# A change to a kernel

A Trainium2 kernel in Tile. Each change is traced through the code before it is run; then its result is given, and at the end why.

## The inputs

From the reference program:

~~~python
D_MODEL = 1024
BATCH = 1
SEQ = 1024
DEPTH = 1
GRID_W = 64
CTX_LEN = 256
EPS = 1e-6
GLA_HEADS = 4
GLA_DK = D_MODEL // (2 * GLA_HEADS)
GLA_DV = D_MODEL // GLA_HEADS
GLA_WIDTH = GLA_HEADS * GLA_DV
GLA_RANK = 16
GLA_TAU = 16.0
GLA_CHUNK = 64
DIFF_DK = 64
DIFF_DV = 2 * DIFF_DK
DIFF_HEADS = D_MODEL // DIFF_DV
DIFF_WIDTH = DIFF_HEADS * DIFF_DV
Q_BLOCK = 128
ROPE_BASE = 10000.0
ROPE_AXIS_DIM = DIFF_DK // 2
IN_SIZES = (GLA_HEADS * GLA_DK, GLA_HEADS * GLA_DK, GLA_WIDTH, GLA_WIDTH, 2 * GLA_RANK,
            DIFF_HEADS * 2 * DIFF_DK, DIFF_HEADS * 2 * DIFF_DK, DIFF_WIDTH, DIFF_WIDTH,
            D_MODEL, D_MODEL)
IN_WIDTH = sum(IN_SIZES)
kernel_name = 'hybrid_gla_diffattn_gated_parallel_block'
_drawn_inputs = setup_inputs
def setup_inputs(seed: int = 0) -> dict:
    key = jax.random.key(seed)
    ks = jax.random.split(key, 17)
    nrm = lambda k, shape, s: jax.random.normal(k, shape, jnp.float32) * s
    return {
        'x': nrm(ks[0], (BATCH, SEQ, D_MODEL), 1.0),
        'c': nrm(ks[1], (BATCH, D_MODEL), 1.0),
        'ctx': nrm(ks[2], (BATCH, CTX_LEN, D_MODEL), 1.0),
        'c_ctx': nrm(ks[3], (D_MODEL,), 1.0),
        'w_ada': nrm(ks[4], (DEPTH, D_MODEL, 3 * D_MODEL), D_MODEL ** -0.5),
        'b_ada': nrm(ks[5], (DEPTH, 3 * D_MODEL), 0.02),
        'w_in': nrm(ks[6], (DEPTH, D_MODEL, IN_WIDTH), D_MODEL ** -0.5),
        'gla_w_decay': nrm(ks[7], (DEPTH, 2, GLA_RANK, GLA_HEADS * GLA_DK), GLA_RANK ** -0.5),
        'gla_b_decay': nrm(ks[8], (DEPTH, 2, GLA_HEADS * GLA_DK), 0.1),
        'gla_norm': 1.0 + nrm(ks[9], (DEPTH, GLA_DV), 0.02),
        'diff_q_norm': 1.0 + nrm(ks[10], (DEPTH, DIFF_DK), 0.02),
        'diff_k_norm': 1.0 + nrm(ks[11], (DEPTH, DIFF_DK), 0.02),
        'diff_lambda': nrm(ks[12], (DEPTH, 4, DIFF_DK), 0.1),
        'diff_norm': 1.0 + nrm(ks[13], (DEPTH, DIFF_DV), 0.02),
        'w_br_gla': nrm(ks[14], (DEPTH, GLA_WIDTH, D_MODEL), GLA_WIDTH ** -0.5),
        'w_br_diff': nrm(ks[15], (DEPTH, DIFF_WIDTH, D_MODEL), DIFF_WIDTH ** -0.5),
        'w_out': nrm(ks[16], (DEPTH, D_MODEL, D_MODEL), D_MODEL ** -0.5),
    }
def setup_inputs(seed=0):
    import zlib
    import numpy as np
    out = dict(_drawn_inputs(seed))
    spreads = {}
    factors = {'ctx': 2.682,
     'gla_b_decay': 4.365,
     'gla_norm': 8.0,
     'diff_q_norm': 8.0,
     'diff_k_norm': 8.0,
     'diff_lambda': 8.0,
     'diff_norm': 8.0}
    for name, (base, spread) in spreads.items():
        noise = np.random.default_rng([zlib.crc32(name.encode()), seed]).standard_normal(out[name].shape)
        drawn = base * np.exp(spread * noise) if base else spread * noise
        out[name] = __import__('jax').numpy.asarray(drawn.astype(out[name].dtype))
    for name, factor in factors.items():
        out[name] = (out[name] * factor).astype(out[name].dtype)
    return out
~~~

## The kernel

This version passes the check below. Parts that the changes do not touch are left out, as marked.

~~~python
import numpy as np
import concourse.bass as bass
import concourse.tile as tile
from concourse import mybir
from concourse.masks import make_identity
F32 = mybir.dt.float32
BF16 = mybir.dt.bfloat16
F32R = mybir.dt.float32r
AF = mybir.ActivationFunctionType
ALU = mybir.AluOpType
AX = mybir.AxisListType
PSUM = bass.MemoryType.PSUM
DRAM = bass.MemoryType.DRAM
P = 128
D = 1024
S = 1024
CTX = 256
T = S + CTX
NK = D // P
EPS = 1e-6
C_GQ, C_GK, C_GV, C_GG, C_LR = 0, 512, 1024, 2048, 3072
C_DQ, C_DK, C_DV, C_DG, C_MG, C_MD = 3104, 4128, 5152, 6176, 7200, 8224
class Hybrid:
    def __init__(self, tc, nc, a, out):
        self.tc, self.nc, self.a, self.out = tc, nc, a, out
# ... lines 26 to 34 stand in the diff
    def dram(self, name, shape, dt=F32):
        return self.dp.tile(shape, dt, tag=name, name=name)
    def dma(self, dst, src):
        if dst.dtype != F32:
            dst = dst.bitcast(F32)
        if src.dtype != F32:
            src = src.bitcast(F32)
        self.nc.sync.dma_start(dst, src)
    def split_from_psum(self, src, hi, lo):
# ... lines 44 to 53 stand in the diff
            tc.tile_pool(name="cst", bufs=1) as self.cp,
            tc.tile_pool(name="sb", bufs=1) as self.sb,
# ... lines 56 to 72 stand in the diff
        self.d_q = [d(f"d_q{h}", [P, S]) for h in range(4)]
        self.d_k = [d(f"d_k{h}", [P, T]) for h in range(4)]
        self.d_la = [[d(f"d_la{r}{h}", [P, T]) for h in range(4)] for r in range(2)]
        self.d_v = [d(f"d_v{h}", [T, 256]) for h in range(4)]
        self.d_gg = [d(f"d_gg{h}", [S, 256]) for h in range(4)]
        self.d_aT = [[d(f"d_aT{j}{i}", [P, S]) for i in range(8)] for j in range(2)]
        self.d_bT = [[d(f"d_bT{j}{i}", [P, S]) for i in range(8)] for j in range(2)]
        self.d_qT = [[d(f"d_qT{j}{i}", [P, S]) for i in range(8)] for j in range(2)]
        self.d_kT = [[d(f"d_kT{j}{i}", [P, T]) for i in range(8)] for j in range(2)]
        self.d_dv = [[d(f"d_dv{j}{i}", [T, P]) for i in range(8)] for j in range(2)]
        self.d_dg = [d(f"d_dg{i}", [S, P]) for i in range(8)]
        self.d_m = [[d(f"d_m{j}{i}", [P, S]) for i in range(8)] for j in range(2)]
    def consts(self):
        nc, a = self.nc, self.a
        self.ident = self.c("ident", [P, P])
# ... lines 88 to 94 stand in the diff
        self.dma(self.rows[0:8], a["c"].rearrange("o (r p) -> (o r) p", p=P))
        self.dma(self.rows[8:16], a["c_ctx"].rearrange("(r p) -> r p", p=P))
        self.dma(self.rows[16:24], a["gla_b_decay"][0].rearrange("e (r p) -> (e r) p", p=P))
        self.dma(self.rows[24:40], a["b_ada"][0, 0:2048].rearrange("(r p) -> r p", p=P))
        th = self.c("th", [16, P])
        nc.scalar.activation(th, self.rows[0:16], AF.Tanh, scale=0.5)
        nc.vector.tensor_scalar(th, th, 1.0, 0.5, ALU.add, ALU.mult)
        nc.vector.tensor_tensor(self.rows[0:16], self.rows[0:16], th, ALU.mult)
        pt = self.ps("tp", [P, 40])
        nc.tensor.transpose(pt, self.rows, self.ident[:40, :40])
        self.col = self.c("col", [P, 40])
        nc.vector.tensor_copy(self.col, pt)
# ... lines 107 to 113 stand in the diff
            xt = self.t("g5", [P, D])
            src = a["x"][0, i * P:(i + 1) * P] if i < 8 else a["ctx"][0, (i - 8) * P:(i - 7) * P]
            self.dma(xt, src)
# ... lines 117 to 135 stand in the diff
            ctx = half == 2
            n = 256 if ctx else 512
            idx = [8, 9] if ctx else [4 * half + j for j in range(4)]
            pt = self.ps("tp", [P, 512])
            for j, i in enumerate(idx):
                nc.tensor.transpose(pt[:, j * P:(j + 1) * P], xs[i][:, k * P:(k + 1) * P], self.ident)
            s = 1 if ctx else 0
            v = self.t("k1" if ctx else "w", [P, n])
            nc.scalar.activation(v, pt[:, :n], AF.Identity, bias=self.shsc[:, k, s:s + 1],
                                 scale=self.shsc[:, 8 + k, s:s + 1])
            hi = self.t("k1" if ctx else "h", [P, n], F32R)
            lo = self.t("k1" if ctx else "h", [P, n], F32R)
            nc.gpsimd.tensor_scalar(hi, v, 1.0, 0.0, ALU.mult, ALU.add)
            nc.vector.tensor_tensor(lo, v, hi.bitcast(F32), ALU.subtract)
            if ctx:
# ... lines 151 to 165 stand in the diff
            xload(i)
            xnorm(i)
        for k in range(NK):
            hblock(k, 2)
        for i in order[6:]:
            xload(i)
            xnorm(i)
        for k in range(NK):
            hblock(k, 1)
    def tables(self):
        nc, a = self.nc, self.a
        def bc(ap, n):
            return ap.unsqueeze(0).to_broadcast([P, n])
        g = self.c("gains", [P, 2, 2, 64])
        for i, nm in enumerate(("diff_q_norm", "diff_k_norm")):
            self.dma(g[:, i, 0], bc(a[nm][0], 64))
            gr = g[:, i, 1].rearrange("p (x h e) -> p x h e", h=2, e=16)
            sr = a[nm][0].rearrange("(x h e) -> x h e", h=2, e=16)
            for hh in range(2):
                self.dma(gr[:, :, hh, :], sr[:, 1 - hh, :].unsqueeze(0).to_broadcast([P, 2, 16]))
        self.gains = g
        self.rope = []
# ... lines 188 to 194 stand in the diff
            self.rope.append(tb)
        self.ggla = self.c("ggla", [P, 256])
        self.dma(self.ggla, bc(a["gla_norm"][0], 256))
        nc.gpsimd.tensor_scalar(self.ggla, self.ggla, 0.5, 0.0, ALU.mult, ALU.add)
        self.gdif = self.c("gdif", [P, P])
        self.dma(self.gdif, bc(a["diff_norm"][0], P))
        nc.gpsimd.tensor_scalar(self.gdif, self.gdif, 1.0 - self.LAM_INIT, 0.5, ALU.mult, ALU.mult)
        lp = self.c("lp", [P, 4, 64])
        self.dma(lp, a["diff_lambda"][0].unsqueeze(0).to_broadcast([P, 4, 64]))
        lm = self.c("lm", [P, 2, 64])
        nc.vector.tensor_tensor(lm, lp[:, 0::2], lp[:, 1::2], ALU.mult)
        ls = self.c("ls", [P, 2])
        nc.vector.tensor_reduce(ls, lm, AX.X, ALU.add)
        nc.scalar.activation(ls, ls, AF.Exp)
        self.nlam = self.c("nlam", [P, 1])
# ... lines 210 to 224 stand in the diff
                ls.append(lo)
        return hs, ls
    def mm3(self, out, sh, sl, mh, ml, first, last):
        nc = self.nc
        nc.tensor.matmul(out, sh, mh, start=first, stop=False)
        nc.tensor.matmul(out, sh, ml, start=False, stop=False)
        nc.tensor.matmul(out, sl, mh, start=False, stop=last)
# ... lines 232 to 235 left out
    def hm(self, j, k, half):
        return self.hc[j][k] if half == 2 else self.hx[j][k][half]
    def job_nat(self, w, tiles, post):
        wh, wl = w
        for i in tiles:
            pm = self.ps("mm", [P, 512])
            for k in range(NK):
                self.mm3(pm, self.hs(0, k, i), self.hs(1, k, i), wh[k], wl[k], k == 0, k == NK - 1)
            post(i, pm)
            yield
    def job_tr(self, w, halves, post):
        wh, wl = w
        for s in range(4):
            for half in halves:
                n = 256 if half == 2 else 512
                pm = self.ps("mm", [P, 512])
                for k in range(NK):
                    self.mm3(pm[:, :n], wh[k][:, s * P:(s + 1) * P], wl[k][:, s * P:(s + 1) * P],
                             self.hm(0, k, half), self.hm(1, k, half), k == 0, k == NK - 1)
                post(s, half, pm[:, :n])
                yield
# ... lines 257 to 260 left out
    def hspan(half):
        return (0, 256) if half == 2 else (CTX + half * 512, 512)
    def phase_a(self):
        self.win = self.a["w_in"][0]
        self.job_lr()
        allt = list(range(8)) + [8, 9]
# ... lines 267 to 303 stand in the diff
            pass
    def job_lr(self):
        nc, a = self.nc, self.a
        raw = self.t("p", [P, NK, 32])
        self.dma(raw, self.win[:, C_LR:C_LR + 32].rearrange("(k p) c -> p k c", p=P))
        wh = self.t("g5", [P, NK, 96], F32R)
        wl = self.t("g5", [P, NK, 96], F32R)
        for r in range(3):
            nc.scalar.activation(wh[:, :, r * 32:(r + 1) * 32], raw, AF.Copy)
# ... lines 313 to 321 left out
        dws = self.t("g5", [96, 1024], F32R)
        nc.scalar.activation(dws, dw, AF.Copy)
        nc.vector.tensor_tensor(dws[64:96], dw[64:96], dws[64:96].bitcast(F32), ALU.subtract)
        lrs = self.t("g5", [96, T], F32R)
        for half in range(3):
            o, n = self.hspan(half)
            pm = self.ps("mm", [P, 512])
            for k in range(NK):
                self.mm3(pm[:96, :n], wh[:, k, :], wl[:, k, :], self.hm(0, k, half), self.hm(1, k, half),
                         k == 0, k == NK - 1)
# ... lines 332 to 337 stand in the diff
                for h in (2 * hh, 2 * hh + 1):
                    bcol = self.col[:, 16 + e * 4 + h:17 + e * 4 + h]
                    et = self.t("g5", [P, T])
# ... lines 341 to 347 stand in the diff
                        nc.vector.tensor_scalar(mt[:, o:o + n], pm[:, :n], bcol, 0.0, ALU.add, ALU.min)
                    nc.vector.scalar_tensor_tensor(et, mt, 2.0, et, ALU.mult, ALU.subtract)
# ... lines 350 to 359 stand in the diff
        self.nc.scalar.activation(st, pm, AF.Copy)
        self.dma(self.d_k[s][:, o:o + n], st)
    def post_gq(self, s, half, pm):
        st = self.t("p", [P, 512])
        self.nc.scalar.activation(st, pm, AF.Copy, scale=float(P) ** -0.5)
        self.dma(self.d_q[s][:, half * 512:(half + 1) * 512], st)
    def post_gv(self, c, i, pm):
        st = self.t("p", [P, 512])
        self.nc.scalar.activation(st, pm, AF.Copy)
        o = self.tok(i)
        for j in range(2):
            self.dma(self.d_v[2 * c + j][o:o + P], st[:, j * 256:(j + 1) * 256])
    def post_dv(self, c, i, pm):
        hi = self.t("p", [P, 512], F32R)
        lo = self.t("p", [P, 512], F32R)
        self.split_from_psum(pm, hi, lo)
        o = self.tok(i)
        for j in range(4):
            self.dma(self.d_dv[0][4 * c + j][o:o + P], hi[:, j * P:(j + 1) * P])
# ... lines 379 to 408 stand in the diff
            nc.tensor.transpose(pt[:, j * P:(j + 1) * P], rf[:, j * P:(j + 1) * P], self.ident)
        hi = self.t("p", [P, 512], F32R)
        lo = self.t("p", [P, 512], F32R)
        self.split_from_psum(pt, hi, lo)
        dst = self.d_kT if isk else self.d_qT
        o = self.tok(i) if isk else i * P
        for j in range(4):
            self.dma(dst[0][4 * c + j][:, o:o + P], hi[:, j * P:(j + 1) * P])
            self.dma(dst[1][4 * c + j][:, o:o + P], lo[:, j * P:(j + 1) * P])
    def post_gate(self, dif, c, i, pm):
        nc = self.nc
        th = self.t("p", [P, 512])
        nc.scalar.activation(th, pm, AF.Tanh, scale=0.5)
        nc.vector.scalar_tensor_tensor(th, th, 1.0, pm, ALU.add, ALU.mult)
        w = P if dif else 256
        g = self.gdif if dif else self.ggla
        n = 512 // w
        tv = th.rearrange("p (n w) -> p n w", w=w)
        nc.gpsimd.tensor_tensor(tv, tv, g.unsqueeze(1).to_broadcast([P, n, w]), ALU.mult)
        dst = self.d_dg if dif else self.d_gg
        for j in range(n):
            self.dma(dst[n * c + j][i * P:(i + 1) * P], tv[:, j])
    def post_m(self, dif, c, s, half, pm):
        st = self.t("p", [P, 512])
        self.nc.scalar.activation(st, pm, AF.Tanh, scale=0.5)
        self.dma(self.d_m[dif][4 * c + s][:, half * 512:(half + 1) * 512], st)
    def gla_head(self, h):
# ... lines 436 to 445 left out
        tb = self.t("sm", [P, 10, 1])
# ... lines 447 to 453 left out
        cf = cf2.rearrange("p (c t) -> p c t", t=P)
# ... lines 455 to 461 left out
        def kstate(g, arg):
# ... lines 463 to 465 left out
            pt = self.ps("gt", [P, 2, P])
            for j in range(2):
                nc.tensor.transpose(pt[:, j], e[:, j], self.ident)
            kt = self.t("k1", [P, 2, P])
# ... lines 470 to 472 left out
            pu = self.ps("gt", [P, 256])
# ... lines 474 to 479 left out
        sb = {}
        st = None
        for g in (0, 4, 3, 2, 1):
            v = vload(g)
            kt = kstate(g, eb[:, 2 * g:2 * g + 2])
            for j in (1, 0):
# ... lines 486 to 490 left out
                st = upd(st, kt, v, j, db[:, c:c + 1], self.t("k1", [P, 256]))
            yield
        stf = None
        for g in range(5):
# ... lines 495 to 547 left out
            for j in range(2):
                c = 2 * g + j
                psc = self.ps("gs", [P, 2, 2, 64])
# ... lines 551 to 554 left out
                sc = self.t("k1", [P, 2, P])
# ... lines 556 to 561 left out
                po = self.ps("go", [P, 256])
# ... lines 563 to 567 left out
                gt = self.t("k1", [P, 256])
                r0 = (c - 2) * P
                self.dma(gt, self.d_gg[h][r0:r0 + P])
                sq = self.t("k1", [P, 256])
                ss = self.t("sm", [P, 1])
                nc.scalar.activation(sq, po, AF.Square, accum_out=ss)
                nc.gpsimd.tensor_scalar(ss, ss, 1.0 / 256, EPS, ALU.mult, ALU.add)
                nc.gpsimd.tensor_tensor(ss, ss, self.nhalf[:, 0:1], ALU.pow)
                nc.vector.scalar_tensor_tensor(sq, po, ss, gt, ALU.mult, ALU.mult)
                pt = self.ps("tp", [P, 2, P])
                for x in range(2):
                    nc.tensor.transpose(pt[:, x], sq[:, x * P:(x + 1) * P], self.ident)
                hi = self.t("k1", [P, 2, P], F32R)
                lo = self.t("k1", [P, 2, P], F32R)
                self.split_from_psum(pt, hi, lo)
                for x in range(2):
# ... lines 584 to 648 stand in the diff
        aT = []
        for kp in range(5):
            pt = self.ps("b1", [P, 2, 256])
            for b in range(2):
# ... lines 653 to 660 stand in the diff
    def att_av(self, r, aT):
        nc = self.nc
        po = self.ps("b1", [P, 256])
        for kt in range(10):
# ... lines 665 to 671 stand in the diff
        nc = self.nc
# ... lines 673 to 679 stand in the diff
            nc.scalar.activation(oo[:, x], pt[:, x], AF.Square, accum_out=ss[:, x:x + 1])
            nc.gpsimd.tensor_tensor(z2[:, x:x + 1], zs[x][:, 0:1], zs[x][:, 0:1], ALU.mult)
        nc.gpsimd.tensor_scalar(ss, ss, 1.0 / P, 0.0, ALU.mult, ALU.add)
        nc.gpsimd.tensor_scalar(z2, z2, EPS, 0.0, ALU.mult, ALU.add)
# ... lines 684 to 713 stand in the diff
        self.att_fin(r, hd, pr, ot, [a0[1], a1[1]])
    def phase_c(self):
# ... lines 716 to 725 stand in the diff
                                  .rearrange("(k p) c -> p k c", p=P))
                for j in range(2):
                    k = 2 * kk + j
                    nc.tensor.matmul(pm, cb[:, k], raw[:, j], start=(k == 0), stop=(k == 7))
            gs = gb[:, c * 512:(c + 1) * 512]
            nc.vector.tensor_tensor(gs, pm, gs, ALU.add)
            nc.gpsimd.tensor_scalar(gs, gs, 0.5, 0.0, ALU.mult, ALU.add)
        wbr = (a["w_br_gla"][0], a["w_br_diff"][0])
        wout = a["w_out"][0]
        steps = []
        for half in range(2):
            for c in range(2):
                for j in range(2):
                    steps.append(("br", half, c, j))
            for c in range(2):
# ... lines 741 to 747 stand in the diff
            for i in range(8):
                pr = []
                for x in range(2):
                    tt = self.t("h", [P, 512], F32R)
                    self.dma(tt, src[j][x][i][:, half * 512:(half + 1) * 512])
                    pr.append(tt)
                r.append(pr)
# ... lines 755 to 759 left out
        y = {}
        for n, (kind, half, c, j) in enumerate(steps):
            nxt = None
            for s in range(4):
                if s == 1 and n + 1 < len(steps):
# ... lines 765 to 803 stand in the diff
            if kind == "br" and half == 0 and c == 1:
                act[j, 1] = ldact(j, 1)
            w = nxt
_INS = ["x", "c", "ctx", "c_ctx", "w_ada", "b_ada", "w_in", "gla_w_decay", "gla_b_decay", "gla_norm",
# ... lines 808 to 816 left out
def kernel(**inputs):
    import concourse.bacc as bacc
    from concourse.bass_utils import run_bass_kernel_spmd
    nc = bacc.Bacc("TRN2", target_bir_lowering=False, num_devices=1)
    arrays, aps = {}, {}
    for name in _INS + ["rope"]:
        arr = _rope_tables() if name == "rope" else np.ascontiguousarray(inputs[name])
        arrays[f"in_{name}"] = arr
        aps[name] = nc.dram_tensor(f"in_{name}", arr.shape, mybir.dt.from_np(arr.dtype), kind="ExternalInput").ap()
    out = nc.dram_tensor("out_dram", (1, S, D), F32, kind="ExternalOutput").ap()
    with tile.TileContext(nc) as tc:
        Hybrid(tc, nc, aps, out).build()
    r = run_bass_kernel_spmd(nc, [arrays], core_ids=[0])
    return r.results[0]["out_dram"]
~~~

## The check

Each version is built for the chip and then run in the instruction-level simulator with its race detector on. The run must end, and the outputs must be finite and agree with the reference within bounds. A version can fail by a data race, a semaphore race, a deadlock, NaN or inf, wrong values, a read of memory that it has not written, or a refusal by the build. The simulator fills memory that was never written with NaN and refuses most reads of bytes that still belong to an earlier tile. Tile gives a tile its slot at its first write; tiles of one tag take their slots in the order in which the code first writes them, while other ready work may be reordered; a deadlock over slots is found when the kernel is built. The race detector takes semaphore waits and drains, with what follows from them, as order. Queue order serves between TensorE's matmuls and transposes, except in the row-tile case below; on another engine it does not order a compute instruction's write after an earlier compute instruction's read, whatever the distance. It also counts as data races, when nothing orders them, two engines on one PSUM bank and 32-partition quadrant, reads included; two matmuls from different row tiles of one tiling mode into one bank and quadrant; and two Pool instructions in which different Q7 cores both read or both write the same 16 partitions, the cores being counted from each operand's start partition. A wait on an engine's compute instruction covers its earlier compute instructions. Most reads of SBUF or PSUM bytes last written under another tensor's name are refused, padding included.

## Change 1, to the kernel above

~~~diff
--- before.py
+++ after.py
@@ -26,9 +26,9 @@
         self.n = 0
     def t(self, tag, shape, dt=F32):
         self.n += 1
-        return self.sb.tile(shape, dt, tag=tag, name=f"{tag}_{self.n}", bufs=self.BUFS[tag])
-    def c(self, name, shape, dt=F32):
-        return self.cp.tile(shape, dt, tag=name, name=name)
+        return getattr(self, self.HOME[tag]).tile(shape, dt, tag=tag, name=f"{tag}_{self.n}", bufs=self.BUFS[tag])
+    def c(self, name, shape, dt=F32, pool=None):
+        return (pool or self.cp).tile(shape, dt, tag=name, name=name)
     def ps(self, tag, shape, dt=F32):
         self.n += 1
         return self.pp.tile(shape, dt, tag=tag, name=f"{tag}_{self.n}", bufs=self.PBUFS[tag])
@@ -44,10 +44,22 @@
         nc = self.nc
         nc.scalar.activation(hi, src, AF.Copy)
         nc.vector.tensor_tensor(lo, src, hi.bitcast(F32), ALU.subtract)
-    BUFS = dict(h=32, k1=24, w=20, raw=3, p=8, g5=6, sm=24)
-    PBUFS_A = dict(mm=3, tp=2, gs=1, go=1, gt=1)
-    PBUFS_B = dict(s3=2, b1=2)
-    PBUFS_C = dict(mm=6)
+    BUFS = dict(
+        h=32, raw=3, sm=24,
+        w=20, p=8, k1=24, g5=6,
+        kqv=20, wt=4, e5=5, at=12, b1k=8,
+        y=5, yy=16, wc=24, o=8,
+    )
+    PBUFS = dict(mm=3, tp=2, gs=1, go=1, gt=1, s5=1, b1=2, mb=1, mc=6)
+    HOME = {}
+    for _t in ("h", "raw", "sm"):
+        HOME[_t] = "sb"
+    for _t in ("w", "p", "k1", "g5"):
+        HOME[_t] = "sbA"
+    for _t in ("kqv", "wt", "e5", "at", "b1k"):
+        HOME[_t] = "sbB"
+    for _t in ("y", "yy", "wc", "o"):
+        HOME[_t] = "sbC"
     def build(self):
         tc = self.tc
         with (
@@ -56,17 +68,23 @@
             tc.tile_pool(name="dr", bufs=1, space=DRAM) as self.dp,
         ):
             self.scratch()
-            with tc.tile_pool(name="psA", bufs=1, space=PSUM) as self.pp:
-                self.PBUFS = self.PBUFS_A
+            with (
+                tc.tile_pool(name="sbA", bufs=1) as self.sbA,
+                tc.tile_pool(name="psA", bufs=1, space=PSUM) as self.pp,
+            ):
                 self.consts()
                 self.prologue()
                 self.tables()
                 self.phase_a()
-            with tc.tile_pool(name="psB", bufs=1, space=PSUM) as self.pp:
-                self.PBUFS = self.PBUFS_B
+            with (
+                tc.tile_pool(name="sbB", bufs=1) as self.sbB,
+                tc.tile_pool(name="psB", bufs=1, space=PSUM) as self.pp,
+            ):
                 self.phase_b()
-            with tc.tile_pool(name="psC", bufs=1, space=PSUM) as self.pp:
-                self.PBUFS = self.PBUFS_C
+            with (
+                tc.tile_pool(name="sbC", bufs=1) as self.sbC,
+                tc.tile_pool(name="psC", bufs=1, space=PSUM) as self.pp,
+            ):
                 self.phase_c()
     def scratch(self):
         d = self.dram
@@ -88,7 +106,7 @@
         make_identity(nc, self.ident)
         self.nhalf = self.c("nhalf", [P, 8])
         nc.gpsimd.memset(self.nhalf, -0.5)
-        self.mask = self.c("mask", [P, T], BF16)
+        self.mask = self.c("mask", [P, T], BF16, self.sbA)
         nc.gpsimd.memset(self.mask, 1.0)
         nc.gpsimd.memset(self.mask[:, 0:T:P], 0.0)
         self.rows = self.c("rows", [40, P])
@@ -107,7 +125,6 @@
     def prologue(self):
         nc, a = self.nc, self.a
         wada = a["w_ada"][0]
-        pa = self.ps("gs", [P, 16, 2])
         xs = [None] * 10
         order = [0, 1, 2, 3, 8, 9, 4, 5, 6, 7]
         def xload(i):
@@ -117,19 +134,34 @@
             xs[i] = xt
         def xnorm(i):
             xt = xs[i]
-            sq = self.t("raw", [P, D])
+            sq = self.t("p", [P, D], BF16)
             ss = self.t("sm", [P, 1])
             nc.scalar.activation(sq, xt, AF.Square, accum_out=ss)
             nc.gpsimd.tensor_scalar(ss, ss, 1.0 / D, EPS, ALU.mult, ALU.add)
             nc.gpsimd.tensor_tensor(ss, ss, self.nhalf[:, 0:1], ALU.pow)
             nc.vector.tensor_scalar(xt, xt, ss, None, ALU.mult)
+        pa = [self.ps(tg, [2, 512]) for tg in ("mm", "mm", "gs", "go")]
+        for k in range(NK):
+            if k % 2 == 0:
+                xload(order[k // 2])
+            wt = [self.t("w", [P, 2, 256]) for _ in range(4)]
+            for m in range(4):
+                self.dma(wt[m], wada[k * P:(k + 1) * P, m * 512:(m + 1) * 512].rearrange("p (a b) -> p a b", a=2))
+            for m in range(4):
+                nc.tensor.matmul(pa[m], self.col[:, k:k + 9:8], wt[m].rearrange("p a b -> p (a b)"),
+                                 start=(k == 0), stop=(k == NK - 1))
+        for i in order[:4]:
+            xnorm(i)
         self.shsc = self.c("shsc", [P, 16, 2])
-        def ada(m):
-            wt = self.t("raw", [P, NK, P])
-            self.dma(wt, wada[:, m * P:(m + 1) * P].rearrange("(k p) c -> p k c", p=P))
-            for k in range(NK):
-                nc.tensor.matmul(pa[:, m, :], wt[:, k, :], self.col[:, k:k + 9:8],
-                                 start=(k == 0), stop=(k == NK - 1))
+        pt = self.ps("gt", [P, 16, 2])
+        for m in range(4):
+            md = self.t("p", [2, 512])
+            nc.scalar.activation(md, pa[m], AF.Copy)
+            for x in range(4):
+                nc.tensor.transpose(pt[:, 4 * m + x], md[:, x * P:(x + 1) * P], self.ident[:2, :2])
+        bb = self.col[:, 24:40].unsqueeze(2).to_broadcast([P, 16, 2])
+        nc.vector.tensor_tensor(self.shsc, pt, bb, ALU.add)
+        nc.vector.tensor_scalar(self.shsc[:, 8:16], self.shsc[:, 8:16], 1.0, None, ALU.add)
         self.hx = [[[None] * 2 for _ in range(NK)] for _ in range(2)]
         self.hc = [[None] * NK for _ in range(2)]
         def hblock(k, half):
@@ -151,15 +183,6 @@
                 self.hc[0][k], self.hc[1][k] = hi, lo
             else:
                 self.hx[0][k][half], self.hx[1][k][half] = hi, lo
-        for i in order[:4]:
-            xload(i)
-            xnorm(i)
-        for m in range(16):
-            ada(m // 2 + 8 * (m % 2))
-        b = self.col[:, 24:40]
-        bb = b.unsqueeze(2).to_broadcast([P, 16, 2])
-        nc.vector.tensor_tensor(self.shsc, pa, bb, ALU.add)
-        nc.vector.tensor_scalar(self.shsc[:, 8:16], self.shsc[:, 8:16], 1.0, None, ALU.add)
         for k in range(NK):
             hblock(k, 0)
         for i in order[4:6]:
@@ -188,7 +211,7 @@
         cs = self.t("g5", [P, 2, 8, 64])
         self.dma(cs, a["rope"].rearrange("c (i p) e -> p c i e", p=P))
         for i in range(2):
-            tb = self.c(f"rope{i}", [P, 2, 8, 64])
+            tb = self.c(f"rope{i}", [P, 2, 8, 64], F32, self.sbA)
             for j in range(2):
                 nc.gpsimd.tensor_tensor(tb[:, j], cs[:, j],
                                         g[:, i, j].unsqueeze(1).to_broadcast([P, 8, 64]), ALU.mult)
@@ -210,15 +233,15 @@
         nc.vector.tensor_tensor(self.nlam, ls[:, 1:2], ls[:, 0:1], ALU.subtract)
         nc.vector.tensor_scalar(self.nlam, self.nlam, self.LAM_INIT, None, ALU.subtract)
     LAM_INIT = 0.8 - 0.6 * float(np.exp(-0.3 * 0))
-    def wload(self, src, c0, n=512):
+    def wload(self, src, c0, tag="w", n=512):
         nc = self.nc
         hs, ls = [], []
         for kk in range(NK // 2):
             raw = self.t("raw", [P, 2, n])
             self.dma(raw, src[kk * 256:(kk + 1) * 256, c0:c0 + n].rearrange("(k p) c -> p k c", p=P))
             for j in range(2):
-                hi = self.t("w", [P, n], F32R)
-                lo = self.t("w", [P, n], F32R)
+                hi = self.t(tag, [P, n], F32R)
+                lo = self.t(tag, [P, n], F32R)
                 nc.scalar.activation(hi, raw[:, j], AF.Copy)
                 nc.vector.tensor_tensor(lo, raw[:, j], hi.bitcast(F32), ALU.subtract)
                 hs.append(hi)
@@ -267,37 +290,36 @@
         jobs = []
         def add(c0, mk):
             jobs.append((c0, mk))
-        add(C_GK, lambda w: self.job_tr(w, [0, 1, 2], self.post_gk))
-        for c in range(2):
-            add(C_GV + c * 512, lambda w, c=c: self.job_nat(w, allt, lambda i, pm: self.post_gv(c, i, pm)))
-        for c in range(2):
-            add(C_DK + c * 512, lambda w, c=c: self.job_nat(w, allt, lambda i, pm: self.post_qk(1, c, i, pm)))
-        for c in range(2):
-            add(C_DV + c * 512, lambda w, c=c: self.job_nat(w, allt, lambda i, pm: self.post_dv(c, i, pm)))
-        n_pre = len(jobs) + 3
+        def nat(c0, tiles, post):
+            for c in range(2):
+                yield c0 + c * 512, lambda w, c=c: self.job_nat(w, tiles, lambda i, pm: post(c, i, pm))
         x8 = list(range(8))
-        add(C_GQ, lambda w: self.job_tr(w, [0, 1], self.post_gq))
-        for c in range(2):
-            add(C_GG + c * 512, lambda w, c=c: self.job_nat(w, x8, lambda i, pm: self.post_gate(0, c, i, pm)))
-        for c in range(2):
-            add(C_DQ + c * 512, lambda w, c=c: self.job_nat(w, x8, lambda i, pm: self.post_qk(0, c, i, pm)))
-        for c in range(2):
-            add(C_DG + c * 512, lambda w, c=c: self.job_nat(w, x8, lambda i, pm: self.post_gate(1, c, i, pm)))
-        for c in range(2):
-            add(C_MG + c * 512, lambda w, c=c: self.job_tr(w, [0, 1], lambda s, h, pm: self.post_m(0, c, s, h, pm)))
-        for c in range(2):
-            add(C_MD + c * 512, lambda w, c=c: self.job_tr(w, [0, 1], lambda s, h, pm: self.post_m(1, c, s, h, pm)))
+        dk = list(nat(C_DK, allt, lambda c, i, pm: self.post_qk(1, c, i, pm)))
+        dv = list(nat(C_DV, allt, self.post_dv))
+        gv = list(nat(C_GV, allt, self.post_gv))
+        gg = list(nat(C_GG, x8, lambda c, i, pm: self.post_gate(0, c, i, pm)))
+        dq = list(nat(C_DQ, x8, lambda c, i, pm: self.post_qk(0, c, i, pm)))
+        dg = list(nat(C_DG, x8, lambda c, i, pm: self.post_gate(1, c, i, pm)))
+        gk = (C_GK, lambda w: self.job_tr(w, [0, 2, 1], self.post_gk))
+        gq = (C_GQ, lambda w: self.job_tr(w, [0, 1], self.post_gq))
+        jobs = [gk, dk[0], dv[0], dk[1], dv[1], gv[0], gv[1], gq, gg[0], gg[1], dq[0], dg[0], dq[1], dg[1]]
+        n_gla = 9
         def gla_all():
             for h in range(4):
                 yield from self.gla_head(h)
         gla = gla_all()
+        la = self.job_la()
         w = self.wload(self.win, jobs[0][0])
+        self.job_lr()
         for n, (c0, mk) in enumerate(jobs):
             nxt = None
             for step, _ in enumerate(mk(w)):
                 if step == 2 and n + 1 < len(jobs):
                     nxt = self.wload(self.win, jobs[n + 1][0])
-                if n >= n_pre:
+                if n < 2:
+                    next(la, None)
+                if n >= n_gla:
+                    next(gla, None)
                     next(gla, None)
             w = nxt
         for _ in gla:
@@ -332,6 +354,10 @@
             dst = lrs[:, o:o + n]
             nc.scalar.activation(dst, pm[:96, :n], AF.Copy)
             nc.vector.tensor_tensor(dst[32:64], pm[32:64, :n], dst[32:64].bitcast(F32), ALU.subtract)
+        self.lr = (dws, lrs)
+    def job_la(self):
+        nc = self.nc
+        dws, lrs = self.lr
         for e in range(2):
             for hh in range(2):
                 ex, mn = [], []
@@ -341,7 +367,7 @@
                     mt = self.t("g5", [P, T])
                     for half in range(3):
                         o, n = self.hspan(half)
-                        pm = self.ps("mm", [P, 512])
+                        pm = self.ps(("gs", "go", "gt")[half], [P, 512])
                         nc.tensor.matmul(pm[:, :n], dws[:, (e * 4 + h) * P:(e * 4 + h + 1) * P], lrs[:, o:o + n],
                                          start=True, stop=True)
                         nc.scalar.activation(et[:, o:o + n], pm[:, :n], AF.Identity, bias=bcol)
@@ -350,10 +376,12 @@
                     nc.scalar.activation(et, et, AF.Exp)
                     ex.append(et)
                     mn.append(mt)
+                    yield
                 for j in range(2):
                     nc.scalar.activation(ex[j], ex[j], AF.Ln, bias=1.0)
                     nc.vector.tensor_tensor(mn[j], mn[j], ex[j], ALU.subtract)
                     self.dma(self.d_la[e][2 * hh + j], mn[j])
+                yield
     def post_gk(self, s, half, pm):
         o, n = self.hspan(half)
         st = self.t("p", [P, n])
@@ -379,30 +407,29 @@
             self.dma(self.d_dv[1][4 * c + j][o:o + P], lo[:, j * P:(j + 1) * P])
     def post_qk(self, isk, c, i, pm):
         nc = self.nc
-        sq = self.t("p", [P, 512])
-        nc.scalar.activation(sq, pm, AF.Square)
+        g8 = lambda ap: ap.unsqueeze(1).to_broadcast([P, 8, 64])
+        pv = pm.rearrange("p (g e) -> p g e", e=64)
+        sq = self.t("p", [P, 8, 64])
+        nc.scalar.activation(sq, pv, AF.Square)
         ss = self.t("sm", [P, 8])
-        nc.vector.tensor_reduce(ss, sq.rearrange("p (g e) -> p g e", e=64), AX.X, ALU.add)
+        nc.vector.tensor_reduce(ss, sq, AX.X, ALU.add)
         nc.gpsimd.tensor_scalar(ss, ss, 1.0 / 64, EPS, ALU.mult, ALU.add)
         nc.gpsimd.tensor_tensor(ss, ss, self.nhalf, ALU.pow)
-        xn = self.t("p", [P, 8, 64])
-        nc.vector.tensor_tensor(xn, pm.rearrange("p (g e) -> p g e", e=64), ss.unsqueeze(2).to_broadcast([P, 8, 64]),
-                                ALU.mult)
+        r = self.t("p", [P, 8, 64])
         if i >= 8:
-            r = self.t("p", [P, 8, 64])
-            nc.gpsimd.tensor_tensor(r, xn, self.gains[:, isk, 0].unsqueeze(1).to_broadcast([P, 8, 64]), ALU.mult)
+            nc.vector.tensor_tensor(r, pv, g8(self.gains[:, isk, 0]), ALU.mult)
         else:
             cs, sn = self.rope[isk][:, 0, i], self.rope[isk][:, 1, i]
-            r = self.t("p", [P, 8, 64])
-            nc.gpsimd.tensor_tensor(r, xn, cs.unsqueeze(1).to_broadcast([P, 8, 64]), ALU.mult)
-            r2 = sq.rearrange("p (g a h e) -> p g a h e", a=2, h=2, e=16)
-            xv = xn.rearrange("p g (a h e) -> p g a h e", a=2, h=2, e=16)
-            sv = sn.rearrange("p (a h e) -> p a h e", a=2, h=2, e=16)
-            for a in range(2):
-                for hh in range(2):
-                    nc.gpsimd.tensor_tensor(r2[:, :, a, hh, :], xv[:, :, a, 1 - hh, :],
-                                            sv[:, a, hh, :].unsqueeze(1).to_broadcast([P, 8, 16]), ALU.mult)
-            nc.vector.tensor_tensor(r, r, sq.rearrange("p (g e) -> p g e", e=64), ALU.add)
+            nc.vector.tensor_tensor(r, pv, g8(cs), ALU.mult)
+            r2 = self.t("p", [P, 8, 64])
+            rv = r2.rearrange("p g (a h e) -> p g a h e", a=2, h=2)
+            xv = pv.rearrange("p g (a h e) -> p g a h e", a=2, h=2)
+            sv = sn.rearrange("p (a h e) -> p a h e", a=2, h=2)
+            for hh in range(2):
+                nc.vector.tensor_tensor(rv[:, :, :, hh], xv[:, :, :, 1 - hh],
+                                        sv[:, :, hh].unsqueeze(1).to_broadcast([P, 8, 2, 16]), ALU.mult)
+            nc.vector.tensor_tensor(r, r, r2, ALU.add)
+        nc.gpsimd.tensor_tensor(r, r, ss.unsqueeze(2).to_broadcast([P, 8, 64]), ALU.mult)
         pt = self.ps("tp", [P, 512])
         rf = r.rearrange("p g e -> p (g e)")
         for j in range(4):
@@ -584,65 +611,63 @@
                     self.dma(self.d_aT[0][2 * h + x][:, r0:r0 + P], hi[:, x])
                     self.dma(self.d_aT[1][2 * h + x][:, r0:r0 + P], lo[:, x])
                 yield
-    SPANS = ((0, 512), (512, 512), (1024, 256))
+    SPANS = (((0, 512), (512, 512), (1024, 256)), ((0, 256), (256, 512), (768, 512)))
     def att_load(self, hd):
-        nc = self.nc
         r = dict(K=[[], []], Q=[[], []], QL=[], VH=[], VL=[])
         for comp in range(2):
             rows = slice(64 * comp, 64 * comp + 64)
             hip = slice(0, 64) if comp == 0 else slice(64, 128)
             lop = slice(64, 128) if comp == 0 else slice(0, 64)
-            for o, n in self.SPANS:
-                kt = self.t("w", [P, n], F32R)
+            for o, n in self.SPANS[comp]:
+                kt = self.t("kqv", [P, n], F32R)
                 self.dma(kt[hip], self.d_kT[0][hd][rows, o:o + n])
                 self.dma(kt[lop], self.d_kT[1][hd][rows, o:o + n])
                 r["K"][comp].append(kt)
-        for half in range(2):
-            cs = slice(half * 512, half * 512 + 512)
-            for comp in range(2):
-                rows = slice(64 * comp, 64 * comp + 64)
-                qt = self.t("w", [P, 512], F32R)
-                for b in range(2):
-                    self.dma(qt[64 * b:64 * b + 64], self.d_qT[0][hd][rows, cs])
-                r["Q"][comp].append(qt)
-            ql = self.t("w", [P, 512], F32R)
-            self.dma(ql, self.d_qT[1][hd][:, cs])
-            r["QL"].append(ql)
+        self.att_loadq(r, hd, 0)
         for j, nm in enumerate(("VH", "VL")):
             for b, n in ((0, 4), (4, 4), (8, 2)):
-                vt = self.t("h", [P, n, P], F32R)
+                vt = self.t("kqv", [P, n, P], F32R)
                 self.dma(vt, self.d_dv[j][hd][b * P:(b + n) * P].rearrange("(c p) e -> p c e", p=P))
                 r[nm].append(vt)
-        r["G"] = self.t("raw", [P, 8, P])
-        self.dma(r["G"], self.d_dg[hd].rearrange("(c p) e -> p c e", p=P))
         return r
+    def att_loadq(self, r, hd, half):
+        cs = slice(half * 512, half * 512 + 512)
+        for comp in range(2):
+            rows = slice(64 * comp, 64 * comp + 64)
+            qt = self.t("kqv", [P, 512], F32R)
+            for b in range(2):
+                self.dma(qt[64 * b:64 * b + 64], self.d_qT[0][hd][rows, cs])
+            r["Q"][comp].append(qt)
+        ql = self.t("kqv", [P, 512], F32R)
+        self.dma(ql, self.d_qT[1][hd][:, cs])
+        r["QL"].append(ql)
     def att_scores(self, r, qt):
         nc = self.nc
         half, qo = qt // 4, (qt % 4) * P
-        E, Z = [], []
         mx = self.t("sm", [P, 2])
         zz = self.t("sm", [P, 2])
+        sc = self.ps("s5", [P, 2 * T])
         for comp in range(2):
             rows = slice(64 * comp, 64 * comp + 64)
-            sc = self.ps("s3", [P, T])
-            for x, (o, n) in enumerate(self.SPANS):
+            for x, (o, n) in enumerate(self.SPANS[comp]):
                 kt = r["K"][comp][x]
-                nc.tensor.matmul(sc[:, o:o + n], r["Q"][comp][half][:, qo:qo + P], kt, start=True, stop=False)
-                nc.tensor.matmul(sc[:, o:o + n], r["QL"][half][rows, qo:qo + P], kt[rows], start=False, stop=True)
-            nc.vector.tensor_reduce(mx[:, comp:comp + 1], sc, AX.X, ALU.max)
+                po = sc[:, comp * T + o:comp * T + o + n]
+                nc.tensor.matmul(po, r["Q"][comp][half][:, qo:qo + P], kt, start=True, stop=False)
+                nc.tensor.matmul(po, r["QL"][half][rows, qo:qo + P], kt[rows], start=False, stop=True)
+        E = []
+        for comp in range(2):
+            sv = sc[:, comp * T:(comp + 1) * T]
+            nc.vector.tensor_reduce(mx[:, comp:comp + 1], sv, AX.X, ALU.max)
             nc.gpsimd.tensor_scalar(mx[:, comp:comp + 1], mx[:, comp:comp + 1], -0.125, 0.0, ALU.mult, ALU.add)
-            e = self.t("g5", [P, T])
-            nc.scalar.activation(e, sc, AF.Exp, bias=mx[:, comp:comp + 1], scale=0.125,
+            e = self.t("e5", [P, T])
+            nc.scalar.activation(e, sv, AF.Exp, bias=mx[:, comp:comp + 1], scale=0.125,
                                  accum_out=zz[:, comp:comp + 1])
             E.append(e)
         cf = self.t("sm", [P, 1])
         nc.vector.reciprocal(cf, zz[:, 1:2])
         nc.vector.tensor_scalar(cf, cf, zz[:, 0:1], self.nlam, ALU.mult, ALU.mult)
-        if qt % 2 == 0 or True:
-            nc.gpsimd.tensor_scalar(E[1], E[1], cf, 0.0, ALU.mult, ALU.add)
-            nc.gpsimd.tensor_tensor(E[0], E[0], E[1], ALU.add)
-        else:
-            nc.vector.scalar_tensor_tensor(E[0], E[1], cf, E[0], ALU.mult, ALU.add)
+        nc.gpsimd.tensor_scalar(E[1], E[1], cf, 0.0, ALU.mult, ALU.add)
+        nc.gpsimd.tensor_tensor(E[0], E[0], E[1], ALU.add)
         return E[0], zz
     def att_trans(self, es):
         nc = self.nc
@@ -653,8 +678,8 @@
                 for x in range(2):
                     kt = 2 * kp + b
                     nc.tensor.transpose(pt[:, b, x * P:(x + 1) * P], es[x][:, kt * P:(kt + 1) * P], self.ident)
-            hi = self.t("h", [P, 2, 256], F32R)
-            lo = self.t("h", [P, 2, 256], F32R)
+            hi = self.t("at", [P, 2, 256], F32R)
+            lo = self.t("at", [P, 2, 256], F32R)
             self.split_from_psum(pt, hi, lo)
             aT.append((hi, lo))
         return aT
@@ -665,7 +690,7 @@
             vh, vl = r["VH"][kt // 4][:, kt % 4], r["VL"][kt // 4][:, kt % 4]
             ah, al = aT[kt // 2][0][:, kt % 2], aT[kt // 2][1][:, kt % 2]
             self.mm3(po, vh, vl, ah, al, kt == 0, kt == 9)
-        ot = self.t("k1", [P, 256])
+        ot = self.t("b1k", [P, 256])
         nc.scalar.activation(ot, po, AF.Copy)
         return ot
     def att_fin(self, r, hd, pr, ot, zs):
@@ -673,7 +698,9 @@
         pt = self.ps("b1", [P, 2, P])
         for x in range(2):
             nc.tensor.transpose(pt[:, x], ot[:, x * P:(x + 1) * P], self.ident)
-        oo = self.t("k1", [P, 2, P])
+        oo = self.t("b1k", [P, 2, P])
+        g = self.t("b1k", [P, 2, P])
+        self.dma(g, self.d_dg[hd][pr * 256:(pr + 1) * 256].rearrange("(c p) e -> p c e", p=P))
         ss = self.t("sm", [P, 2])
         z2 = self.t("sm", [P, 2])
         for x in range(2):
@@ -684,30 +711,55 @@
         nc.gpsimd.tensor_tensor(ss, ss, z2, ALU.add)
         nc.gpsimd.tensor_tensor(ss, ss, self.nhalf[:, 0:2], ALU.pow)
         for x in range(2):
-            nc.vector.scalar_tensor_tensor(oo[:, x], pt[:, x], ss[:, x:x + 1], r["G"][:, 2 * pr + x], ALU.mult, ALU.mult)
+            nc.vector.scalar_tensor_tensor(oo[:, x], pt[:, x], ss[:, x:x + 1], g[:, x], ALU.mult, ALU.mult)
         pb = self.ps("b1", [P, 2, P])
         for x in range(2):
             nc.tensor.transpose(pb[:, x], oo[:, x], self.ident)
-        hi = self.t("k1", [P, 2, P], F32R)
-        lo = self.t("k1", [P, 2, P], F32R)
+        hi = self.t("b1k", [P, 2, P], F32R)
+        lo = self.t("b1k", [P, 2, P], F32R)
         self.split_from_psum(pb, hi, lo)
         for j, b in enumerate((hi, lo)):
             self.dma(self.d_bT[j][hd][:, pr * 256:(pr + 1) * 256], b.rearrange("p x t -> p (x t)"))
+    def fill(self):
+        nc = self.nc
+        for dif, c0 in ((0, C_MG), (1, C_MD)):
+            for s in range(8):
+                raw = self.t("raw", [P, NK, P])
+                o = c0 + s * P
+                self.dma(raw, self.win[:, o:o + P].rearrange("(k p) c -> p k c", p=P))
+                hi = self.t("wt", [P, NK, P], F32R)
+                lo = self.t("wt", [P, NK, P], F32R)
+                nc.scalar.activation(hi, raw, AF.Copy)
+                nc.vector.tensor_tensor(lo, raw, hi.bitcast(F32), ALU.subtract)
+                for half in range(2):
+                    pm = self.ps("mb", [P, 512])
+                    for k in range(NK):
+                        self.mm3(pm, hi[:, k], lo[:, k], self.hm(0, k, half), self.hm(1, k, half), k == 0, k == NK - 1)
+                    st = self.t("at", [P, 512])
+                    nc.scalar.activation(st, pm, AF.Tanh, scale=0.5)
+                    self.dma(self.d_m[dif][s][:, half * 512:(half + 1) * 512], st)
+                    yield
     def phase_b(self):
         pend = None
-        r = None
+        fill = self.fill()
         nxt = self.att_load(0)
+        next(fill)
         for hd in range(8):
             r = nxt
             for pr in range(4):
-                if pr == 1 and hd < 7:
+                if pr == 1:
+                    self.att_loadq(r, hd, 1)
+                if pr == 2 and hd < 7:
                     nxt = self.att_load(hd + 1)
                 a0 = self.att_scores(r, 2 * pr)
-                a1 = self.att_scores(r, 2 * pr + 1)
                 if pend:
                     self.att_tail(*pend)
+                a1 = self.att_scores(r, 2 * pr + 1)
+                next(fill, None)
                 pend = (r, hd, pr, a0, a1)
         self.att_tail(*pend)
+        for _ in fill:
+            pass
     def att_tail(self, r, hd, pr, a0, a1):
         aT = self.att_trans([a0[0], a1[0]])
         ot = self.att_av(r, aT)
@@ -716,10 +768,10 @@
         nc, a = self.nc, self.a
         cb = self.t("raw", [P, NK, P])
         nc.vector.tensor_copy(cb, self.col[:, 0:8].unsqueeze(2).to_broadcast([P, NK, P]))
-        gb = self.t("g5", [P, D])
+        gb = self.c("gb", [P, D], F32, self.sbC)
         self.dma(gb, a["b_ada"][0, 2048:3072].unsqueeze(0).to_broadcast([P, D]))
         for c in range(2):
-            pm = self.ps("mm", [P, 512])
+            pm = self.ps("mc", [P, 512])
             for kk in range(4):
                 raw = self.t("raw", [P, 2, 512])
                 self.dma(raw, a["w_ada"][0, kk * 256:(kk + 1) * 256, 2048 + c * 512:2560 + c * 512]
@@ -741,7 +793,7 @@
                 steps.append(("out", half, c, 0))
         def ldw(s):
             kind, half, c, j = s
-            return self.wload(wbr[j] if kind == "br" else wout, c * 512)
+            return self.wload(wbr[j] if kind == "br" else wout, c * 512, "wc")
         src = (self.d_aT, self.d_bT)
         def ldact(j, half):
             r = []
@@ -765,39 +817,33 @@
                     nxt = ldw(steps[n + 1])
                 if kind == "br":
                     dt = 4 * c + s
-                    mt = self.t("p", [P, 512])
+                    mt = self.t("o", [P, 512])
                     self.dma(mt, self.d_m[j][dt][:, half * 512:(half + 1) * 512])
-                    pm = self.ps("mm", [P, 512])
+                    pm = self.ps("mc", [P, 512])
                     for k in range(NK):
                         ah, al = act[j, half][k]
                         self.mm3(pm, w[0][k][:, s * P:(s + 1) * P], w[1][k][:, s * P:(s + 1) * P], ah, al,
                                  k == 0, k == NK - 1)
                     if j == 0:
-                        y[dt] = self.t("p", [P, 512])
+                        y[dt] = self.t("y", [P, 512])
                         nc.vector.scalar_tensor_tensor(y[dt], mt, 1.0, pm, ALU.add, ALU.mult)
                     else:
                         nc.vector.scalar_tensor_tensor(mt, mt, 1.0, pm, ALU.add, ALU.mult)
                         nc.vector.tensor_tensor(mt, mt, y[dt], ALU.add)
-                        if dt < 5:
-                            yy = self.t("g5", [P, 2, 512], F32R)
-                            parts = [(yy[:, 0], yy[:, 1])]
-                        else:
-                            parts = [(self.t("k1", [P, 256], F32R), self.t("k1", [P, 256], F32R)) for _ in range(2)]
-                        n_ = 512 // len(parts)
-                        for x, (hi, lo) in enumerate(parts):
-                            sx = mt[:, x * n_:(x + 1) * n_]
-                            nc.scalar.activation(hi, sx, AF.Copy)
-                            nc.vector.tensor_tensor(lo, sx, hi.bitcast(F32), ALU.subtract)
-                        y[dt] = [(hi[:, o:o + P], lo[:, o:o + P]) for hi, lo in parts for o in range(0, n_, P)]
+                        hi = self.t("yy", [P, 512], F32R)
+                        lo = self.t("yy", [P, 512], F32R)
+                        nc.scalar.activation(hi, mt, AF.Copy)
+                        nc.vector.tensor_tensor(lo, mt, hi.bitcast(F32), ALU.subtract)
+                        y[dt] = (hi, lo)
                 else:
                     row = half * 512 + s * P
-                    xt = self.t("p", [P, 512])
+                    xt = self.t("o", [P, 512])
                     self.dma(xt, a["x"][0, row:row + P, c * 512:(c + 1) * 512])
-                    pm = self.ps("mm", [P, 512])
+                    pm = self.ps("mc", [P, 512])
                     for k in range(NK):
-                        self.mm3(pm, y[k][s][0], y[k][s][1], w[0][k], w[1][k],
+                        self.mm3(pm, y[k][0][:, s * P:(s + 1) * P], y[k][1][:, s * P:(s + 1) * P], w[0][k], w[1][k],
                                  k == 0, k == NK - 1)
-                    ot = self.t("p", [P, 512])
+                    ot = self.t("o", [P, 512])
                     nc.vector.tensor_tensor(ot, pm, gb[:, c * 512:(c + 1) * 512], ALU.mult)
                     nc.vector.tensor_tensor(ot, ot, xt, ALU.add)
                     self.dma(self.out[0, row:row + P, c * 512:(c + 1) * 512], ot)
~~~

### Trace

1. Hunks, in order.
- `t`/`c`: tags are routed to pools `sb`, `sbA`, `sbB`, `sbC`; new `BUFS`, one `PBUFS`.
- `build`: one SBUF pool per phase beside each PSUM pool.
- `mask` and `rope` move to `sbA`.
- `prologue`: `sq` becomes a BF16 `p` tile; the adaLN matmul is turned round into four `pa` tiles `[2, 512]` (tags mm, mm, gs, go), then transposed into `gt`.
- `wload` takes a tag.
- `phase_a`: new job order, `n_gla = 9`, added `la = self.job_la()` and `self.job_lr()`; the m jobs leave.
- `job_lr` is split; `job_la` is a generator using PSUM gs, go, gt.
- `post_qk`: rope read from PSUM on VectorE, `ss` applied last.
- Attention: `kqv`, `e5`, `at`, `b1k` tags, one `s5` score tile, `g` per pair, `fill` with `mb`.
- `phase_c`: tags `o`, `y`, `yy`, `wc`, `mc`.

2. PSUM space. A: mm 3 + tp 2 + gs + go + gt = 8 banks. B: `s5` is 2560 fp32 = 5 banks, b1 2, mb 1 = 8. C: 6. All fit. Score spans: comp 0 covers 0-512, 512-1024, 1024-1280; comp 1 covers 1280-1536, 1536-2048, 2048-2560. No matmul crosses a bank. Bank 2 holds two groups, but the first has ended (`stop=True`) before the second's `start=True`, which clears bits and leaves data.

3. SBUF space, KiB per partition. `sb`: h 64, raw 12, sm 1.5. `sbA`: w 40, p 16, k1 24, g5 30, mask 2.5, rope 8 = 120.5; with `sb` about 198 plus constants near 4, the same tags as before the change. `sbB`: kqv 40, wt 16, e5 25, at 24, b1k 8 = 113. `sbC`: y 10, yy 32, wc 48, o 16, gb 4 = 110. Both are smaller than A.

4. Prologue. Each `k` writes four `w` tiles and their readers are the four matmuls of that `k`; 20 slots rotate freely. `self.col[:, k:k + 9:8]` is `[128, 2]` stationary, output `[2, 512]`, four distinct banks. Transposes write `pt[:, 4m+x]`, indices 0 to 15; 0-7 are shift and 8-15 scale, as `hblock` reads them. BF16 `sq` is 2 KiB and only `accum_out` is used.

5. `phase_a` keeps the context line `self.job_lr()` after `self.win = ...`, and the diff adds a second `self.job_lr()` after the first `wload`. So `job_lr` runs twice. Are there enough `g5` slots (6)? First call writes `wh`, `wl`, possibly `dw` (lines 313 to 321 are left out), `dws`, `lrs`. `self.lr` is overwritten by the second call, so the first `dws`, `lrs` have no later reader and are released after their own writes. The second call's tiles take slots as the first call's are freed by work that precedes them. PSUM `mm` rotates. The repeat costs time and ends with the same values.

6. `job_la`, `g5` slots. Held throughout: `dws`, `lrs`. Per `hh`: `et`, `mt` for two heads = 4. Total 6, equal to `g5=6` and to the need of the old inline loop. `wh`, `wl` are freed by then. The jobs gk and dk[0] use no `g5` tile. The next `hh` waits on the Ln, subtract and DMA traced just before; nothing in that chain waits on later code. Closed at exactly six.

7. Is `job_la` exhausted? Yields: 2 `e` × 2 `hh` × (2 heads + 1) = 12, the last one after the final DMA. Job gk has 4 × 3 = 12 steps, so the twelfth `next` traces the last `d_la` store. Further calls return `None`. Every `d_la[e][h]` is written long before GLA. The gs, go, gt tiles `[P, 512]` are one bank each.

8. When does GLA start? `jobs` indices: gk 0, dk0 1, dv0 2, dk1 3, dv1 4, gv0 5, gv1 6, gq 7, gg0 8, gg1 9, dq0 10. `n >= n_gla` first holds at gg[1]. Before the change `n_pre` = 7 + 3 = 10 started GLA after gg[1] (index 9) had ended; now it starts during it. gg[1] writes `d_gg[2]`, `d_gg[3]` through `dst[n * c + j]`. Does a head read these early? Head 0 reads `d_gg[0]`, written in job 8. Printed yields per head: 5 in the backward loop, plus one per output chunk; `r0 = (c - 2) * P` gives chunks c = 2 to 9, so 8, at least 13 in all. Job 9 has 8 steps × 2 = 16 `next` calls, which reach at most early head 1, reading `d_gg[1]`. Head 2 needs more than 26 calls, so it begins in job 10 or later, after all of gg[1] is traced.

9. `post_qk`. Scaling by `ss` after the rotation is equal, since `ss` is one value per 64-group and the swap stays inside the group. Each VectorE op has one PSUM input, which the Trainium skill page "PSUM — Partial Sum Buffer" sets as the limit. `xv[:, :, :, 1 - hh]` is `[P, 8, 2, 16]`, three free dims, matching the broadcast `sv`. The GpSimd multiply touches SBUF only. ScalarE `Square` and VectorE read one `pm` bank; Tile serialises same-bank pairs of engines within a tensor. `p` tiles: 5 per call of 8.

10. Score tile hazards. ScalarE `Exp` of comp 0 and VectorE max of comp 1 share bank 2 of one tensor, serialised the same way. Row tiles: the second matmul has 64 rows, partitions 0-63 for comp 0 and 64-127 for comp 1. Bank 2 receives rows 0-63 (comp 0, span 2), then a 128-row matmul, then rows 64-127 (comp 1, span 0). These two 64-row matmuls are different row tiles of one tiling mode writing one bank on all four quadrants. Before the change each comp had its own `s3` tile, so this is new. What orders them? Both write `sc`; between two TensorE instructions Tile gives queue order only, and the check accepts queue order on TensorE except across row tiles. The Trainium skill page "PSUM — Partial Sum Buffer" states that different row tiles may not reach one bank at once and that software must synchronise them. The matmul between them, `Q[1]` against `K[1][0]` with `start=True`, waits at most on DMA loads; all readers of `sc` were moved after both comps, so no wait on TensorE lies between. The pair is unordered on the first call, `qt = 0`, `hd = 0`.

11. Remaining slots. `kqv`: a head holds K 6 + Q 3 + V 6 = 15, plus 3 at `pr == 1` = 18. At `pr == 2` the next head's loads are traced: two slots free, then half-0 Q and QL (3) are released after scores of `qt` 3; the rest wait for slots of head `hd`. Its remaining scores need no new load, but `att_fin` loads `g` and stores on the same sync queue; Tile may reorder ready work, so a deadlock is possible, not certain. `e5`: at most 2 + 2 live of 5. `at`: 10 plus `st` of 12. `h` stays 32 live through phase B, and V has left that tag. `fill`: 32 yields, 1 + 32 calls.

12. Phase C. `yy` holds 8 × 2 = 16; the second half's writes follow the first half's `out` steps. `y` 4 of 5, `wc` 16 live plus 8 prefetch, `o` short-lived.

13. Weighing. The repeated `job_lr`, the early GLA start and the space sums close. Step 10 stands on every schedule: two 64-row matmuls from opposite row tiles in bank 2 of `sc` with only queue order. The `kqv` shortage of step 11 would be met earlier, at build, but is only possible. Forecast: a data race on PSUM in the first `att_scores`.

Verdict before the run: it fails with a data race (chance of passing: 14 in 100).

### Result

The version failed with a data race.

~~~text
PsumBankConflict: PSUM bank conflict (core 0): PE WRITE(s5_1822_8991) and the earlier PE WRITE(s5_1822_8991) both use PSUM bank 3, partitions 0-31, and nothing orders them: the earlier instruction is PE instruction #4005 and engine PE is only synchronized with PE instructions through #3977. PSUM collision: two Tensor Engine matmuls from different row tiles (stationary operands at SBUF partitions 0 and 64, tiling mode 64x128) write the same PSUM bank quadrant (partitions 0-127 and 0-127) without ordering. The PE array runs different row tiles of one tiling mode concurrently; on trn2 this is NRT error 1004 (PSUM_COLLISION) at 4 or more fp32 columns per matmul and silently wrong sums at 1-2 columns.
Prior Instruction I-8997 :  PE Matmult out=[dt.float32@s5_1822_8991_set+1024:[[2560, 128], [1, 256]]] in=[dt.float32r@kqv_1802_8923_set:[[256, 64], [1, 256]], dt.float32r@kqv_1808_8941_set:[[512, 64], [1, 128]]] start_tensor_calc=False stop_tensor_calc=True tile_size=(64, 128) tile_position=(0, 0) 
Current Instruction I-8999 :  PE Matmult out=[dt.float32@s5_1822_8991_set+1280:[[2560, 128], [1, 256]]] in=[dt.float32r@kqv_1803_8926_set+16384:[[256, 64], [1, 256]], dt.float32r@kqv_1808_8941_set+32768:[[512, 64], [1, 128]]] start_tensor_calc=False stop_tensor_calc=True tile_size=(64, 128) tile_position=(64, 0) 
~~~

## Trying a fix

Step 10 found this fault. I-8997 ends span 2 of component 0 (offset 1024, rows 0-63) and I-8999 ends span 0 of component 1 (offset 1280, rows 64-127). Both lie in one bank of `s5_1822_8991`, with waits only through #3977.

~~~diff
--- before.py
+++ after.py
@@ -655,8 +655,8 @@
                 nc.tensor.matmul(po, r["Q"][comp][half][:, qo:qo + P], kt, start=True, stop=False)
                 nc.tensor.matmul(po, r["QL"][half][rows, qo:qo + P], kt[rows], start=False, stop=True)
+            nc.vector.tensor_reduce(mx[:, comp:comp + 1], sc[:, comp * T:(comp + 1) * T], AX.X, ALU.max)
         E = []
         for comp in range(2):
             sv = sc[:, comp * T:(comp + 1) * T]
-            nc.vector.tensor_reduce(mx[:, comp:comp + 1], sv, AX.X, ALU.max)
             nc.gpsimd.tensor_scalar(mx[:, comp:comp + 1], mx[:, comp:comp + 1], -0.125, 0.0, ALU.mult, ALU.add)
             e = self.t("e5", [P, T])
~~~

The maximum of component 0 waits for its last 64-row matmul, and the first matmul of component 1 in the shared bank must wait for that VectorE read, because Tile orders different engines on one bank of a tensor. This closes a TensorE, VectorE, TensorE chain. Slots, banks and values stay the same. Across calls, the single `s5` slot waits for its readers. The build has already passed the slot question; a later race or wrong value that the first stop hid is the remaining risk. Chance of passing: 84 in 100.

The patched version passed the check.

The run confirms that the earlier maximum orders the pair, and that no second fault lay behind it; the patched version was not run on a chip. It cures the fault. It gives up running component 1's score matmuls straight after component 0's: they now wait for component 0's maximum. Moving component 1's maximum too was not needed: in the shared bank it now comes before component 0's `Exp`. The two moves were not run apart. No printed line needs the same mend.

## Why change 1 failed

The rule comes from the message and from the Trainium skill page "PSUM — Partial Sum Buffer": different row tiles of one tiling mode must not write one bank and 32-partition quadrant without software ordering. The check does not accept queue order across row tiles. The kernel before the change had the same 64-row matmul, but each comp had its own `s3` tile, and so its own banks.

On a chip such a collision at 256 columns is error 1004. One 128-row matmul stands between the pair; whether it keeps them apart was not run.

The trace in hindsight. A count is false: step 3 puts the constants near 4 KiB per partition, while the printed `cp` tiles (`ident`, `rows`, `th`, `gains`, `ggla`, `gdif`, `lp`, `lm` and the small ones) sum to about 6 KiB. The kernel built, so the slip changed nothing. Step 10 decided it. Its "bank 2" counts from the tile's start; the message's bank 3 likely means `s5` starts at bank 1.

The result settles step 11's doubt: the kernel built, so `kqv=20` with 18 live tiles gave no deadlock, and the patched version passed with the same slots.

Step 5 (`dw`), step 8 (yields per GLA head) and step 3 (`k1` tile sizes) rested on left-out lines.

To carry over. When a change lets PSUM outputs share a bank, map each matmul's columns to banks and its output partitions to quadrants, and note its operands' start partition. Two matmuls of one tiling mode from different row tiles that write one bank and 32-partition quadrant need a wait or an explicit drain between them; separate banks, separate quadrants or operands in the same row tile, a full 128-row form among them, remove the conflict.
